# A change to a kernel

A Trainium2 kernel in raw Bass. Each change is traced through the code before it is run; then its result is given, and at the end why.

## The inputs

From the reference program:

~~~python
D_MODEL = 2048
BATCH = 1
SEQ = 256
DEPTH = 2
MIX_WIDTH = D_MODEL
N_MIXERS = 4
GROUP_WIDTH = MIX_WIDTH // N_MIXERS
FN_HEADS = 4
FN_HEAD_DIM = GROUP_WIDTH // FN_HEADS
S5_GROUP_CH = 16
S5_GROUPS = GROUP_WIDTH // S5_GROUP_CH
S5_STATE = 64
HEAD_DIM = 128
ATT_HEADS = GROUP_WIDTH // HEAD_DIM
KV_HEADS = ATT_HEADS // 2
Q_BLOCK = 128
GRID_W = 64
ROPE_THETA = 10000.0
AXIS_ROT_DIM = HEAD_DIM // 2
RW_HEAD_DIM = 64
RW_HEADS = GROUP_WIDTH // RW_HEAD_DIM
RW_DECAY_LORA = 32
RW_AICL_LORA = 32
RW_GATE_LORA = 96
RW_GN_EPS = 64e-5
PEER_HEADS = 8
PEER_KEY_DIM = 128
PEER_HALF = PEER_KEY_DIM // 2
PEER_N_KEYS = 128
PEER_EXPERTS = PEER_N_KEYS * PEER_N_KEYS
PEER_TOPK = 16
PEER_CHUNK = 128
NORM_EPS = 1e-6
COL_SIZES = (GROUP_WIDTH, GROUP_WIDTH, ATT_HEADS * HEAD_DIM, KV_HEADS * HEAD_DIM,
             KV_HEADS * HEAD_DIM, GROUP_WIDTH, GROUP_WIDTH, GROUP_WIDTH, GROUP_WIDTH)
PROJ_WIDTH = sum(COL_SIZES)
kernel_name = 'hymba_style_hybrid_encoder_peer'
~~~

The reference program's inputs, by name, type and shape:

~~~text
x: float32 [1, 256, 2048]
norm_mix: float32 [2, 2048]
w_in: float32 [2, 2048, 4096]
fourier_w: float32 [2, 512, 512]
s5_lam_re: float32 [2, 2, 32, 64]
s5_lam_im: float32 [2, 2, 32, 64]
s5_log_step: float32 [2, 2, 32]
s5_b_re: float32 [2, 2, 32, 64, 16]
s5_b_im: float32 [2, 2, 32, 64, 16]
s5_c_re: float32 [2, 2, 32, 16, 64]
s5_c_im: float32 [2, 2, 32, 16, 64]
s5_d: float32 [2, 32, 16]
s5_w_glu: float32 [2, 512, 512]
attn_q_norm: float32 [2, 128]
attn_k_norm: float32 [2, 128]
rwkv_mu: float32 [2, 4, 2, 512]
rwkv_w0: float32 [2, 2, 512]
rwkv_w1: float32 [2, 2, 512, 32]
rwkv_w2: float32 [2, 2, 32, 512]
rwkv_a0: float32 [2, 2, 512]
rwkv_a1: float32 [2, 2, 512, 32]
rwkv_a2: float32 [2, 2, 32, 512]
rwkv_g1: float32 [2, 512, 96]
rwkv_g2: float32 [2, 96, 512]
rwkv_k_k: float32 [2, 512]
rwkv_k_a: float32 [2, 512]
rwkv_r_k: float32 [2, 8, 64]
rwkv_ln_w: float32 [2, 512]
rwkv_ln_b: float32 [2, 512]
branch_norm: float32 [2, 2048]
w_out: float32 [2, 2048, 2048]
norm_ffn: float32 [2, 2048]
peer_w_query: float32 [2, 2048, 1024]
peer_sub_keys: float32 [2, 8, 2, 128, 64]
peer_u: float32 [2, 16384, 2048]
peer_v: float32 [2, 16384, 2048]
~~~

## The kernel

This version passes the check below. Parts that the changes do not touch are left out, as marked.

~~~python
import math
from contextlib import ExitStack
import numpy as np
import concourse.bass as bass
from concourse import mybir
P = 128
F32 = mybir.dt.float32
U32 = mybir.dt.uint32
ALU = mybir.AluOpType
ACT = mybir.ActivationFunctionType
AX = mybir.AxisListType
DEPTH, SEQ, D = 2, 256, 2048
TB = SEQ // P
KT = D // P
GW = 512
GT = GW // P
# ... lines 17 to 19 left out
HEAD = 128
SCALE = HEAD ** -0.5
S5P, S5C, S5G = 64, 16, 32
CH = 32
NCH = SEQ // CH
# ... lines 25 to 40 stand in the diff
                  ("r_k", 4), ("ln_w", 4), ("ln_b", 4), ("branch", 16), ("s5_d", 4), ("q_norm", 1), ("k_norm", 1)):
    ROWS[_name] = (sum(n for _, n in ROWS.values()), _n)
NROWS = sum(n for _, n in ROWS.values())
assert NROWS <= P
MIX_TABLES = ("rot", "cos", "sin", "dft_ch", "dft_seq")
def constants(mixing):
    p = np.arange(P)[:, None]
    q = np.arange(P)[None, :]
    parts = {"ident": p == q, "ones": np.ones((P, P)), "heads": p // RH == q // RH}
# ... lines 50 to 54 left out
    parts["cos"] = np.tile(np.cos(ang).T, (2, 1))
    parts["sin"] = np.tile(np.sin(ang).T, (2, 1))
# ... lines 57 to 60 left out
    parts["dft_seq"] = np.concatenate([np.cos(sq), -np.sin(sq)], 2).reshape(P, TB * 2 * SEQ)
    s16, s32 = p // 16 == q // 16, p // CH == q // CH
    parts["m16U"], parts["m16L"] = s16 & (q > p), s16 & (q < p)
    parts["mXU"], parts["mXL"] = s32 & ~s16 & (q > p), s32 & ~s16 & (q < p)
    parts["m32U"], parts["m32L"] = s32 & (q > p), s32 & (q < p)
# ... lines 66 to 71 stand in the diff
    parts["eps_kk"] = np.full((P, 1), 1e-12)
    parts["eps_gn"] = np.full((P, 1), 64e-5)
    parts = {k: v for k, v in parts.items() if (k in MIX_TABLES) == mixing}
    where, at = {}, 0
    for k, v in parts.items():
        where[k] = (at, at + v.shape[1])
        at += v.shape[1]
    return np.concatenate([np.asarray(v, np.float64) for v in parts.values()], 1).astype(np.float32), where
class Steps:
    def __init__(self, engine, own):
        self.engine, self.own, self.count = engine, own, {}
    def __call__(self, instruction, sem=None, wait=True):
        sem = self.own if sem is None else sem
        instruction.then_inc(sem, 1)
        self.count[sem.name] = self.count.get(sem.name, 0) + 1
        if wait:
            self.engine.wait_ge(sem, self.count[sem.name])
def build(nc, t, out):
    _, where = constants(False)
    whole = ExitStack()
    with whole:
        first_sem = []
        def sem(name):
            s = whole.enter_context(nc.semaphore(name))
            first_sem.append(s)
            return s
        def sb(stack, name, shape, dt=F32):
            return stack.enter_context(nc.sbuf_tensor(name, shape, dt))
        def ps(stack, name, shape, dt=F32):
            return stack.enter_context(nc.psum_tensor(name, shape, dt))
        x = sb(whole, "x", [P, TB, D])
# ... lines 103 to 121 stand in the diff
            ycT = sb(rw, "ycT", [P, 16, SEQ])
            low = nc.sbuf_base
            rwT = sb(rw, "rwT", [P, 16, SEQ])
            mix = ExitStack()
            mixT = sb(mix, "mixT", [P, 16, SEQ])
            mixers(nc, t, layer, sem, sb, ps, c, col, x, pcol, mus, mixT, rwT, ycT)
            mix.close()
            arena = sb(rw, "arena", [P, 9 * 1024])
            bank = ps(rw, "bank", [P, 8, 512])
            out_w = {"place": arena[:, 0:8192].rearrange("p (i k n) -> p i k n", i=2, k=HALF_K),
# ... lines 132 to 147 stand in the diff
                def _(sp):
                    for s in first_sem[kept:]:
                        sp.sem_clear(s)
        with nc.Block() as block:
            @block.sync
            def _(sp):
                sp.dma_start(out[0].rearrange("(b p) d -> p b d", p=P), x[:]).then_inc(stored, 16)
                sp.wait_ge(stored, 16)
# ... lines 156 to 161 left out
EL = 16
def mixers(nc, t, layer, sem, sb, ps, c, col, x, pcol, mus, mixT, rwT, ycT):
# ... lines 164 to 168 left out
    dve_own, act_own = sem("pj_dve"), sem("pj_act")
    raw_in, wglu_in, exp_ready, turn_mm, turn_out = [sem("s5_" + n) for n in ("raw_in", "wglu_in", "exp", "turn_mm",
                                                                             "turn_out")]
    table_ready, bu_mm, bu_used, x_ready, y_mm = [sem("s5_" + n) for n in ("table", "bu_mm", "bu_used", "x", "y_mm")]
    c_ready, pre_ready, gelu_ready, glu_mm, glu_out = [sem("s5_" + n) for n in ("c", "pre", "gelu", "glu_mm", "glu_out")]
    w_four_in, unit_mm, unit_out, sq_ready = sem("at_w_in"), sem("at_mm"), sem("at_out"), sem("at_sq")
    qn_ready, rope_ready, max_ready, exps_ready, prob_ready = [sem("at_" + n) for n in ("qn", "rope", "max", "exp", "prob")]
    with ExitStack() as st:
        _, table_at = constants(True)
        tables = sb(st, "mix_tables", [P, table_at["dft_seq"][1]])
        def mt(name, a=None, b=None):
            lo, hi = table_at[name]
            return tables[:, lo if a is None else lo + a:hi if b is None else lo + b]
        rows = sb(st, "pj_rows", [P, P])
# ... lines 183 to 186 left out
        hT = sb(st, "pj_hT", [P, KT, SEQ])
# ... lines 188 to 193 left out
        table = sb(st, "s5_table", [P, 2, 2, 1024])
# ... lines 195 to 198 left out
        bank = ps(st, "pj_bank", [P, 8, 512])
# ... lines 200 to 204 left out
        left = pieces_at(8)
        assert PARTS * left == PARTS_BEFORE + PARTS_BATCH * 8 and left == len(PIECES) - 3
        flat = lambda a: a.rearrange("p h n -> p (h n)")
# ... lines 208 to 223 left out
        with nc.Block() as block:
            def rows_load(engine, which):
                for name, src in which:
# ... lines 227 to 230 left out
                    engine.dma_start(rows[a:a + n, :], r.rearrange("(n p) -> n p", p=P)).then_inc(rows_in, 16)
            @block.sync
            def _(sp):
                rows_load(sp, ROW_SRC)
                for i, name in enumerate(("s5_lam_re", "s5_lam_im")):
                    sp.dma_start(srow[32 * i:32 * i + 32, :],
                                 t[name][layer].rearrange("d (g e) p -> (d g) (e p)", e=2)).then_inc(rows_in, 16)
                sp.dma_start(ls2[64:96, :], t["s5_log_step"][layer].rearrange("d (g e) -> (d g) e", e=2))\
                    .then_inc(rows_in, 16)
                for n, u in enumerate(PIECES):
                    if n == 2:
                        for i, name in enumerate(("s5_b_re", "s5_b_im")):
                            sp.dma_start(raw[:, i].rearrange("p (q h) -> p q h", q=32),
                                         t[name][layer].rearrange("d (g e) p h -> (e p) (d g) h", e=2)).then_inc(raw_in, 16)
                        for i, name in enumerate(("s5_c_re", "s5_c_im")):
                            sp.dma_start(raw[:, 2 + i].rearrange("p (q n) -> p q n", q=8),
                                         t[name][layer].rearrange("d (q g) h p -> (g h) (d q) p", q=GT)).then_inc(raw_in, 16)
# ... lines 248 to 259 left out
            def _(pe):
                mmul, tr = nc.tensor.matmul, nc.tensor.transpose
# ... lines 262 to 275 left out
                def parts(first, count):
# ... lines 277 to 291 left out
                for u in range(8):
# ... lines 293 to 295 left out
                    for q in range(4):
                        j = d * 4 + q
                        src = bexp[part][:, 4 * j:4 * j + 4, :].rearrange("p a b -> p (a b)") if which == 0 \
# ... lines 299 to 669 left out
    V, src = nc.vector, rwT[:, 4 * kind + i, :]
# ... lines 671 to 687 left out
        mm = nc.tensor.matmul(bank[:, out_bank(n) + b, :], ycT[:, kh * HALF_K + k, b * P:b * P + P], out_w["place"][:, i % 2, k, :],
                              start=(kh == 0 and k == 0), stop=(kh == 1 and k == HALF_K - 1), skip_group_check=True)
    if last == TB * HALF_K:
        mm.then_inc(out_w["used"], 1)
def rwkv(nc, t, layer, sem, sb, bank, c, col, mus, rwT, ycT, arena, out_w):
# ... lines 693 to 697 left out
    def at(events, i, name):
        return i * len(events) + events.index(name) + 1
# ... lines 700 to 703 left out
    state_mm, out_mm, state_ready, y_ready = sem("rw_state_mm"), sem("rw_out_mm"), sem("rw_state"), sem("rw_y_ready")
    norm_sq, norm_mm, norm_root = sem("rw_norm_sq"), sem("rw_norm_mm"), sem("rw_norm_root")
    stat_mm, root_ready, sqd_ready = sem("rw_stat_mm"), sem("rw_root"), sem("rw_sqd")
    dve_own, act_own, sq_d_ready = sem("rw_dve_own"), sem("rw_act_own"), sem("rw_sq_d")
    Q = 2 * GT
    with ExitStack() as st:
# ... lines 710 to 713 left out
        low = sb(st, "rw_low", [P, SEQ])
# ... lines 715 to 723 left out
        sr, sk, sv, kk = [sb(st, f"rw_{n}", [P, SEQ]) for n in ("sr", "sk", "sv", "kkn")]
        kq = sb(st, "rw_kq", [P, SEQ])
        kd, kb, Pc, IP, Pe, D1, BH, KH, wend, BTc = [sb(st, f"rw_{n}", [P, 2, SEQ]) for n in
                                                     ("kd", "kb", "pc", "ip", "pe", "d1", "bh", "kh", "wend", "btc")]
# ... lines 728 to 745 left out
        flat = lambda a: a.rearrange("p a s -> p (a s)")
# ... lines 747 to 750 left out
        with nc.Block() as block:
            @block.sync
            def _(sp):
                for d in range(2):
                    sp.dma_start(w1[:, :, 32 * d:32 * d + 32], t["rwkv_w1"][layer, d].rearrange("(k p) n -> p k n", p=P))\
                        .then_inc(w_in, 16)
                    sp.dma_start(w1[:, :, 64 + 32 * d:96 + 32 * d],
                                 t["rwkv_a1"][layer, d].rearrange("(k p) n -> p k n", p=P)).then_inc(w_in, 16)
                sp.dma_start(g1[:], t["rwkv_g1"][layer].rearrange("(k p) n -> p k n", p=P)).then_inc(w_in, 16)
                for d in range(2):
                    sp.dma_start(w2[32 * d:32 * d + 32, :], t["rwkv_w2"][layer, d]).then_inc(up_in, 16)
                    sp.dma_start(w2[64 + 32 * d:96 + 32 * d, :], t["rwkv_a2"][layer, d]).then_inc(up_in, 16)
                sp.dma_start(g2[:], t["rwkv_g2"][layer]).then_inc(up_in, 16)
                sp.wait_ge(pe_ev, at(PE_EV, GT - 1, "gh1"))
                for i in range(EARLY + 2):
                    if i >= 2:
                        sp.wait_ge(out_w["used"], i - 1)
                    out_piece(nc, t, layer, out_w, sp, i)
# ... lines 769 to 1035 left out
            def _(dve):
# ... lines 1037 to 1108 left out
                for i in range(GT):
# ... lines 1110 to 1124 left out
                            do(V.tensor_tensor(mats["W"][:, d], mats["NT"][:, d],
                                               c("ident").unsqueeze(1).to_broadcast([P, 4, P]), ALU.add), wait=False)
# ... lines 1127 to 1139 left out
                            do(V.tensor_tensor(jk(mats["W"], d), bank[:, (0 if name == "w4" else 4) + d, :],
                                               jk(mats["W"], d), ALU.add), dve_ev, wait=False)
# ... lines 1142 to 1165 left out
                    for d in range(2):
                        pe(f"gh{d}")
                        dst = G[:, ::-1, 2 * i + d, :] if d else G[:, :, 2 * i + d, :]
                        src = bank[:, 2:6, 0:256].rearrange("p q (b n) -> p b q n", b=TB)[:, :, :, 0:RH]
# ... lines 1170 to 1198 left out
                for k in range(12, KT):
                    do(V.scalar_tensor_tensor(ycT[:, k, :], ycT[:, k, :], col("branch", k), rstd_d[:], ALU.mult, ALU.mult),
                       wait=(k == KT - 1))
def query_piece(nc, t, layer, query, engine, h):
    engine.dma_start(query["w"][:, h % WRING], t["peer_w_query"][layer][:, h * P:(h + 1) * P]
                     .rearrange("(k p) n -> p k n", p=P)).then_inc(query["w_in"][h % WRING], 16)
def query_products(nc, query, bank, hT, h, first, last):
    for k in range(first, last):
        mm = nc.tensor.matmul(bank[:, h % 2, 0:SEQ], query["w"][:, h % WRING, k, :], hT[k // 4][:, k % 4, :], start=(k == 0),
                              stop=(k == KT - 1), skip_group_check=True)
    return mm
def route(nc, t, layer, sem, sb, bank, c, col, x, ycT, hT, query, out_w):
    small_in, x_added, turn_mm = sem("rt_small_in"), sem("rt_x"), sem("rt_turn_mm")
    sums_ready, sum_ready, rms_ready = sem("rt_sums"), sem("rt_sum"), sem("rt_rms")
    hT_ready, sk_mm, sk_out = sem("rt_hT"), sem("rt_sk_mm"), sem("rt_sk_out")
    dve_own, act_own = sem("rt_dve"), sem("rt_act")
    with ExitStack() as st:
        sk, skT, rms, squares = query["sk"], query["skT"], query["rms"], query["squares"]
        ssq = sb(st, "rt_ssq", [P, 2, 4])
        with nc.Block() as block:
            @block.sync
            def _(sp):
                sp.dma_start(sk[:], t["peer_sub_keys"][layer].rearrange("h e k d -> k h e d")).then_inc(small_in, 16)
                for i in range(EARLY + 2, len(OUT_PIECES)):
                    sp.wait_ge(out_w["used"], i - 1)
                    out_piece(nc, t, layer, out_w, sp, i)
                for h in range(WRING):
                    query_piece(nc, t, layer, query, sp, h)
            @block.tensor
            def _(pe):
                tr = nc.tensor.transpose
                def turn(g):
                    pe.wait_ge(x_added, 2 * g + 2)
# ... lines 1232 to 1236 left out
                for i in range(EARLY, len(OUT_PIECES)):
                    if i == len(OUT_PIECES) - 2:
                        pe.wait_ge(small_in, 16)
                        pe.wait_ge(x_added, 2)
# ... lines 1241 to 1250 left out
                pe.wait_ge(query["w_in"][0], 16)
# ... lines 1252 to 1257 left out
            def _(act):
                do = Steps(act, act_own)
                A = nc.scalar
                for g in range(4):
                    if g == 2:
                        act.wait_ge(sk_mm, 1)
                        for i in range(2):
                            do(A.copy(skT[:, 4 * i:4 * i + 4].rearrange("p h k -> p (h k)"), bank[:, 6 + i, :]), sk_out)
                    for b in range(TB):
                        act.wait_ge(x_added, 2 * g + b + 1)
                        do(A.activation(squares[:], x[:, b, g * GW:(g + 1) * GW], ACT.Square,
                                        accum_out=ssq[:, b, g:g + 1]), sums_ready)
                act.wait_ge(sum_ready, 1)
                do(A.activation(rms[:, 1], rms[:, 0], ACT.Sqrt, scale=1.0 / D, bias=c("eps")), rms_ready)
            @block.vector
            def _(dve):
                do = Steps(dve, dve_own)
                V = nc.vector
                def turned(g):
                    dve.wait_ge(turn_mm, g + 1)
                    a = 6 if g == 3 else out_bank(g)
                    do(V.tensor_tensor(hT[g].rearrange("p k (b s) -> p b k s", b=TB),
                                       bank[:, a:a + 2, :].rearrange("p b (k s) -> p b k s", k=4),
                                       col("norm_ffn", 4 * g, 4).unsqueeze(1).unsqueeze(3).to_broadcast([P, TB, 4, P]),
                                       ALU.mult), hT_ready)
                for g in range(4):
                    if g == 3:
                        turned(0)
                        turned(1)
                    dve.wait_ge(out_w["used"], 5 + g)
                    for b in range(TB):
                        xs = x[:, b, g * GW:(g + 1) * GW]
                        do(V.tensor_tensor(xs, bank[:, out_bank(g) + b, :], xs, ALU.add), x_added)
                turned(2)
                turned(3)
                dve.wait_ge(sums_ready, 8)
# ... lines 1294 to 1300 stand in the diff
    best_ready, exp_ready, picks_ready, picks_mm, picks_out = [sem("ex_" + n) for n in ("best", "exp", "picks", "picks_mm",
# ... lines 1302 to 1329 stand in the diff
                def u_tile(i, slot, free):
                    if free is not None:
                        sp.wait_ge(tile_mm, free)
                    sp.dma_start(ring[:, slot, :], t["peer_uT"][layer, i].rearrange("p k e -> p (k e)"))\
                        .then_inc(tile_in[slot], 16)
# ... lines 1335 to 1338 left out
                for h in range(WRING, PEER_H):
                    sp.wait_ge(q_mm, h - WRING + 1)
# ... lines 1341 to 1350 left out
                for i in range(ahead):
                    v_tile(i, (TILES + i) % SLOTS, TILES + i + 1 - SLOTS)
                with sp.Fori(0, (TILES - ahead) // SLOTS) as lap:
                    for e in range(SLOTS):
# ... lines 1355 to 1360 stand in the diff
                def scores(h):
                    pe.wait_ge(q_out, h + 1)
                    if h:
                        pe.wait_ge(score_out, 2 * h)
# ... lines 1365 to 1370 left out
                for h in range(PEER_H):
                    pe.wait_ge(query["w_in"][h % WRING], 16 * (h // WRING + 1))
                    query_products(nc, query, bank, hT, h, 0 if h else 12, KT).then_inc(q_mm, 1)
                    if h == 4:
# ... lines 1375 to 1377 left out
                        mm.then_inc(rms_mm, 1)
                    if h != 1:
                        scores(max(h - 1, 0))
                scores(PEER_H - 1)
                def tile(j):
# ... lines 1383 to 1434 stand in the diff
                def scores_out(h):
                    act.wait_ge(score_mm, h + 1)
                    for b in range(TB):
                        A.activation(score[:, b * PEER_H + h], bank[:, 2:4, b * P:b * P + P], ACT.Copy,
                                     scale=query["rms"][:, 2, b:b + 1]).then_inc(score_out, 1)
                for h in range(PEER_H):
                    act.wait_ge(q_mm, h + 1)
                    A.copy(qT[:, h % 2, :], bank[:, h % 2, 0:SEQ]).then_inc(q_out, 1)
                    if h != 1:
                        scores_out(max(h - 1, 0))
# ... lines 1445 to 1479 stand in the diff
                V = nc.vector
                def top16(values, out_v, out_i):
                    rest = left[:, 0:values.shape[-1]]
                    do(V.max(out_v[:, 0:8], values))
# ... lines 1484 to 1487 left out
                def find(b, h):
                    dve.wait_ge(score_out, 2 * h + 2)
                    for i in range(2):
                        top16(score[:, b * PEER_H + h, i, :], top_v[:, i, :], top_i[:, i, :])
                    do(V.tensor_copy(top_f[:], top_i[:]), wait=False)
                    two = [P, TOPK, TOPK]
                    do(V.tensor_tensor(cand[:], top_v[:, 0].unsqueeze(2).to_broadcast(two),
                                       top_v[:, 1].unsqueeze(1).to_broadcast(two), ALU.add))
                    raw = picks[:, b, 2, h, :]
                    top16(cand[:].rearrange("p i j -> p (i j)"), raw, pos[:])
                    do(V.tensor_scalar(half_u[:, 0], pos[:], 4, None, ALU.logical_shift_right), wait=False)
                    do(V.tensor_scalar(half_u[:, 1], pos[:], 15, None, ALU.bitwise_and))
                    do(V.tensor_copy(half_f[:], half_u[:]))
                    three = [P, 2, TOPK, TOPK]
                    do(V.tensor_tensor(hot[:], half_f[:].unsqueeze(3).to_broadcast(three),
                                       c("iota", 0, TOPK).unsqueeze(1).unsqueeze(1).to_broadcast(three), ALU.is_equal))
                    do(V.tensor_tensor(hot[:], hot[:], top_f[:].unsqueeze(2).to_broadcast(three), ALU.mult))
                    do(V.tensor_reduce(picks[:, b, 0:2, h, :], hot[:], AX.X, ALU.add))
                def over_best(b):
                    g = picks[:, b, 2]
                    do(V.tensor_tensor(best[:, b], g, g[:, :, 0:1].to_broadcast([P, PEER_H, TOPK]), ALU.subtract), best_ready,
# ... lines 1509 to 1519 stand in the diff
                        V.tensor_scalar(hot2[:, g % 2, i, :], c("iota"), picksT[:, 1, n:n + 1], None, ALU.is_equal)
# ... lines 1521 to 1569 stand in the diff
        "branch_norm", "w_out", "norm_ffn", "peer_w_query", "peer_sub_keys", "peer_u", "peer_v"]
def kernel(**inputs):
# ... lines 1572 to 1578 stand in the diff
    t = {n[3:]: nc.dram_tensor(n, a.shape, mybir.dt.from_np(a.dtype), kind="ExternalInput").ap() for n, a in arrays.items()}
    out = nc.dram_tensor("out_x", (1, SEQ, D), F32, kind="ExternalOutput").ap()
    build(nc, t, out)
    r = run_bass_kernel_spmd(nc, [arrays], core_ids=[0])
    return r.results[0]["out_x"]
~~~

## The check

Each version is built for the chip and then run in the instruction-level simulator with its race detector on. The run must end, and the outputs must be finite and agree with the reference within bounds. A version can fail by a data race, a semaphore race, a deadlock, NaN or inf, wrong values, a read of memory that it has not written, or a refusal by the build. The simulator fills memory that was never written with NaN and refuses most reads of bytes that still belong to an earlier tile.

## Change 1, to the kernel above

~~~diff
--- before.py
+++ after.py
@@ -25,16 +25,24 @@
 CPB = P // CH
 RH = 64
 PEER_H, KEYS, TOPK = 8, 128, 16
+EXPERTS = KEYS * KEYS
 HALF_K = 8
 WRING = 3
 TILES = KEYS
 SLOTS = 3
+RING = 4
+SET, SETS, STEPS = 32, 3, 32
+DENSE = SEQ - SET * SETS
+ROWS_IN = SETS * 2 * STEPS
 GROUP = 4
-GROUPS = SEQ // GROUP
-FIRST = 60
-A_BANKS = (4, 5, 6)
-G_BANKS = (7, 0, 1)
-OUT_BANKS = (0, 1, 2, 3, 7, 6, 4, 5)
+GROUPS = DENSE // GROUP
+FIRST = 64
+BEFORE = 30
+WIDEN_0, EXPS_1, WIDEN_1, FOLD_0 = 2, 16, 90, 114
+WIDEN_2, FOLD_1, FOLD_1_AT = 36, 80, 152
+A_BANKS = (4, 5, 3)
+G_BANKS = (0, 1, 2)
+OUT_BANKS = (0, 1, 2, 3, 4, 5)
 T_A, T_B, T_Q, T_K, T_V, T_R, T_RK, T_RV, T_RZ = 0, 4, 8, 12, 14, 16, 20, 24, 28
 ROWS = {}
 for _name, _n in (("norm_mix", 16), ("norm_ffn", 16), ("mu", 32), ("w0", 8), ("a0", 8), ("k_k", 4), ("k_a", 4),
@@ -66,6 +74,7 @@
     parts["m32Ui"], parts["m32Li"] = s32 & (q >= p), s32 & (q <= p)
     parts["ident64"] = (p % RH) == np.arange(RH)[None, :]
     parts["iota"] = np.tile(np.arange(KEYS)[None, :], (P, 1))
+    parts["fold"] = (p % SET) == np.arange(SET)[None, :]
     parts["even"] = (p // S5C) % 2 == 0
     parts["odd"] = (p // S5C) % 2 == 1
     parts["eps"] = np.full((P, 1), NORM_EPS)
@@ -103,19 +112,24 @@
         consts = sb(whole, "consts", [P, where["eps_gn"][1]])
         pcol = sb(whole, "pcol", [P, NROWS])
         mus = sb(whole, "mus", [P, 16])
+        layer_base = sb(whole, "layer_base", [P, 1])
         def c(name, a=None, b=None):
             lo, hi = where[name]
             return consts[:, lo if a is None else lo + a:hi if b is None else lo + b]
         def col(name, i=0, n=1):
             at = ROWS[name][0] + i
             return pcol[:, at:at + n]
-        loaded, stored = sem("loaded"), sem("stored")
+        loaded, base_set, stored = sem("loaded"), sem("base_set"), sem("stored")
         with nc.Block() as block:
             @block.sync
             def _(sp):
                 sp.dma_start(consts[:], t["consts"]).then_inc(loaded, 16)
                 sp.dma_start(x[:], t["x"][0].rearrange("(b p) d -> p b d", p=P)).then_inc(loaded, 16)
                 sp.wait_ge(loaded, 32)
+            @block.vector
+            def _(dve):
+                dve.memset(layer_base[:], 0.0).then_inc(base_set, 1)
+                dve.wait_ge(base_set, 1)
         kept = len(first_sem)
         with nc.Fori(0, DEPTH) as layer:
             rw = ExitStack()
@@ -132,16 +146,15 @@
                      "in": [sem(f"out_w_in{i}") for i in range(2)], "used": sem("out_w_used")}
             rwkv(nc, t, layer, sem, sb, bank, c, col, mus, rwT, ycT, arena, out_w)
             KB = 1024
-            W = nc.alloc_sbuf_tensor_at("ex_W", [P, TILES, SEQ], F32, offset=low)
-            under = sb(rw, "under_W", [P, (low + 128 * KB - nc.sbuf_base) // 4])
-            at = lambda name, shape, kb, dt=F32: nc.alloc_sbuf_tensor_at(name, shape, dt, offset=int(low + kb * KB))
-            query = {"w": at("query_w", [P, WRING, KT, P], 52), "skT": at("skT", [P, PEER_H, KEYS], 76),
-                     "sk": at("rt_sk", [P, PEER_H, 2, KEYS // 2], 80), "squares": at("rt_squares", [P, GW], 84),
+            W = nc.alloc_sbuf_tensor_at("ex_W", [P, TILES, DENSE], F32, offset=low)
+            sb(rw, "under_W", [P, (low + 80 * KB - nc.sbuf_base) // 4])
+            at = lambda name, shape, kb: nc.alloc_sbuf_tensor_at(name, shape, F32, offset=low + kb * KB)
+            query = {"w": at("query_w", [P, WRING, KT, P], 56), "skT": at("skT", [P, PEER_H, KEYS], 4),
+                     "sk": at("rt_sk", [P, PEER_H, 2, KEYS // 2], 0), "squares": at("rt_squares", [P, GW], 8),
                      "rms": sb(rw, "rms", [P, 3, TB]), "w_in": [sem(f"query_in{i}") for i in range(WRING)]}
-            score = at("score", [P, TB * PEER_H, 2, KEYS], 112)
             hT = [ycT[:, 4 * g:4 * g + 4] for g in range(4)]
             route(nc, t, layer, sem, sb, bank, c, col, x, ycT, hT, query, out_w)
-            experts(nc, t, layer, sem, sb, at, bank, c, x, hT, score, query, W)
+            experts(nc, t, layer, sem, sb, bank, c, x, hT, query, W, low, layer_base)
             rw.close()
             with nc.Block() as block:
                 @block.sync
@@ -1294,7 +1307,9 @@
                 do(V.tensor_reduce(rms[:, 0], ssq[:], AX.X, ALU.add), sum_ready)
                 dve.wait_ge(rms_ready, 1)
                 do(V.reciprocal(rms[:, 2], rms[:, 1]))
-def experts(nc, t, layer, sem, sb, at, bank, c, x, hT, score, query, W):
+def served(j):
+    return BEFORE + max(j - FIRST + 1, 0) * 9 // 10
+def experts(nc, t, layer, sem, sb, bank, c, x, hT, query, W, low, layer_base):
     q_mm, q_out, score_mm, score_out = [sem("ex_" + n) for n in ("q_mm", "q_out", "score_mm", "score_out")]
     rms_wide, rms_mm, h_scaled = sem("ex_rms_wide"), sem("ex_rms_mm"), sem("ex_h_scaled")
     tile_in, tile_mm, tile_out = [sem(f"ex_tile_in{i}") for i in range(SLOTS)], sem("ex_tile_mm"), sem("ex_tile_out")
@@ -1302,28 +1317,45 @@
                                                                                      "picks_out")]
     hot_ready, gates_mm, gates_put, gates_times, tile_times = [sem("ex_" + n) for n in ("hot", "gates_mm", "gates_put",
                                                                                       "gates_times", "tile_times")]
-    out_mm, x_added, dve_own = sem("ex_out_mm"), sem("ex_x_added"), sem("ex_dve")
+    four_ready, rows_ready, place_free, dots_ready, gelu_ready, sums_ready = [sem("ex_" + n) for n in ("four", "rows", "place_free", "dots",
+                                                                                          "gelu", "sums")]
+    row_in = [sem(f"ex_row_in{i}") for i in range(RING)]
+    wide_mm, wide_out, fold_mm, fold_added = [sem("ex_" + n) for n in ("wide_mm", "wide_out", "fold_mm", "fold_added")]
+    out_mm, out_out, back_mm, x_added, dve_own = [sem("ex_" + n) for n in ("out_mm", "out_out", "back_mm", "x_added", "dve")]
     with ExitStack() as st:
+        at = lambda name, shape, kb, dt=F32: nc.alloc_sbuf_tensor_at(name, shape, dt, offset=int(low + kb * 1024))
+        qT, wide = at("ex_qT", [P, 2, SEQ], 10), at("ex_rms_w", [P, TB, P], 12)
+        score = at("score", [P, TB * PEER_H, 2, KEYS], 40)
         ring = sb(st, "ex_tile", [P, SLOTS, KT * P])
-        picksT = sb(st, "ex_picksT", [P, 3, SEQ])
+        place = sb(st, "ex_row", [P, RING, D])
+        h_wide = sb(st, "ex_h_wide", [P, D])
+        four = sb(st, "ex_four", [P, 4, P])
+        scratch = nc.sbuf_base
+        sums = sb(st, "ex_sums", [P, D])
         hot1 = sb(st, "ex_hot1", [P, 2, GROUP, KEYS])
+        before_hot = nc.sbuf_base
         hot2 = sb(st, "ex_hot2", [P, 2, GROUP, KEYS])
-        act_w = sb(st, "ex_gelu", [P, 2, SEQ])
-        qT = at("ex_qT", [P, 2, SEQ], 86)
-        wide = at("ex_rms_w", [P, TB, P], 88)
-        left = at("ex_left", [P, 256], 90)
-        cand = at("ex_cand", [P, TOPK, TOPK], 91)
-        hot = at("ex_match", [P, 2, TOPK, TOPK], 92)
-        picks = at("ex_picks", [P, TB, 3, PEER_H, TOPK], 94)
-        small = 97
-        top_v = at("ex_top_v", [P, 2, TOPK], small)
-        top_i = at("ex_top_i", [P, 2, TOPK], small + 0.125, U32)
-        top_f = at("ex_top_f", [P, 2, TOPK], small + 0.25)
-        pos = at("ex_pos", [P, TOPK], small + 0.375, U32)
-        half_u = at("ex_half_u", [P, 2, TOPK], small + 0.5, U32)
-        half_f = at("ex_half_f", [P, 2, TOPK], small + 0.625)
-        best = at("ex_best", [P, TB, PEER_H, TOPK], 99)
-        total = at("ex_total", [P, TB, 2, PEER_H], small + 0.75)
+        act_w = sb(st, "ex_gelu", [P, 2, DENSE])
+        picksT = sb(st, "ex_picksT", [P, 3, DENSE])
+        rows = sb(st, "ex_rows", [P, SETS, STEPS], U32)
+        share_w = sb(st, "ex_share", [P, SETS, STEPS])
+        dot, dot_gelu = sb(st, "ex_dot", [P, STEPS]), sb(st, "ex_dot_gelu", [P, STEPS])
+        weight = sb(st, "ex_weight", [P, STEPS])
+        over = lambda name, shape, kb, dt=F32: nc.alloc_sbuf_tensor_at(name, shape, dt, offset=int(scratch + kb * 1024))
+        left, cand = over("ex_left", [P, 256], 0), over("ex_cand", [P, TOPK, TOPK], 1)
+        hot = over("ex_match", [P, 2, TOPK, TOPK], 2)
+        rows_f = over("ex_rows_f", [P, PEER_H, TOPK], 4)
+        top_v = over("ex_top_v", [P, 2, TOPK], 5)
+        top_i = over("ex_top_i", [P, 2, TOPK], 5.125, U32)
+        top_f = over("ex_top_f", [P, 2, TOPK], 5.25)
+        pos = over("ex_pos", [P, TOPK], 5.375, U32)
+        half_u = over("ex_half_u", [P, 2, TOPK], 5.5, U32)
+        half_f = over("ex_half_f", [P, 2, TOPK], 5.625)
+        total = over("ex_total", [P, TB, 2, PEER_H], 5.75)
+        picks = nc.alloc_sbuf_tensor_at("ex_picks", [P, TB, 3, PEER_H, TOPK], F32, offset=before_hot)
+        best = nc.alloc_sbuf_tensor_at("ex_best", [P, TB, PEER_H, TOPK], F32, offset=before_hot + 3072)
+        outT = W[:, 0:KT, :]
+        tables = [t[n].rearrange("l e d -> (l e) d") for n in ("peer_u", "peer_v")]
         with nc.Block() as block:
             @block.sync
             def _(sp):
@@ -1355,6 +1387,17 @@
                         v_tile(lap * SLOTS + (ahead + e), e, lap * SLOTS + (TILES + ahead + e + 1 - SLOTS))
                 for i in range(ahead + (TILES - ahead) // SLOTS * SLOTS, TILES):
                     v_tile(i, (TILES + i) % SLOTS, TILES + i + 1 - SLOTS)
+            @block.gpsimd
+            def _(pool):
+                pool.wait_ge(rows_ready, SETS * 4)
+                for n in range(ROWS_IN):
+                    s, table, step = n // (2 * STEPS), n // STEPS % 2, n % STEPS
+                    if n >= RING:
+                        pool.wait_ge(place_free, n - RING + 1)
+                    nc.gpsimd.indirect_dma_start(
+                        out=place[:, n % RING, :], out_offset=None, in_=tables[table][:, :],
+                        in_offset=bass.IndirectOffsetOnAxis(ap=rows[:, s, step:step + 1], axis=0))\
+                        .then_inc(row_in[n % RING], 16)
             @block.tensor
             def _(pe):
                 mmul, tr = nc.tensor.matmul, nc.tensor.transpose
@@ -1383,52 +1426,96 @@
                     pe.wait_ge(tile_in[j % SLOTS], 16 * (j // SLOTS + 1))
                     if j >= len(A_BANKS):
                         pe.wait_ge(tile_out, j - len(A_BANKS) + 1)
-                    o = bank[:, A_BANKS[j % len(A_BANKS)], 0:SEQ]
+                    elif j == 2:
+                        pe.wait_ge(score_out, TB * PEER_H)
+                    o = bank[:, A_BANKS[j % len(A_BANKS)], 0:DENSE]
                     for k in range(KT):
                         if j == 0 and k % 4 == 0:
                             pe.wait_ge(h_scaled, k // 4 + 1)
-                        mm = mmul(o, ring[:, j % SLOTS, k * P:k * P + P], hT[k // 4][:, k % 4, :], start=(k == 0),
+                        mm = mmul(o, ring[:, j % SLOTS, k * P:k * P + P], hT[k // 4][:, k % 4, 0:DENSE], start=(k == 0),
                                   stop=(k == KT - 1))
                     mm.then_inc(tile_mm, 1)
                 def gates(g):
                     pe.wait_ge(hot_ready, g + 1)
                     if g >= len(G_BANKS):
                         pe.wait_ge(gates_times, g - len(G_BANKS) + 1)
-                        pe.wait_ge(gates_put, g - len(G_BANKS) + 1)
                     for i in range(GROUP):
                         mm = mmul(bank[:, G_BANKS[g % len(G_BANKS)], i * KEYS:i * KEYS + KEYS], hot2[:, g % 2, i, :],
                                   hot1[:, g % 2, i, :], start=(i == 0), stop=True, skip_group_check=True)
                     mm.then_inc(gates_mm, 1)
+                def widen(s, g):
+                    pe.wait_ge(four_ready, 4 * s + g + 1)
+                    if g >= 2:
+                        pe.wait_ge(wide_out, 4 * s + g - 1)
+                    elif s == 1:
+                        pe.wait_ge(*((picks_out, 1), (wide_out, 4))[g])
+                    elif s == 2:
+                        pe.wait_ge(fold_added, 3 + g)
+                    for k in range(4):
+                        mm = tr(bank[:, 6 + g % 2, k * P:k * P + P], four[:, k, :], c("ident"))
+                    mm.then_inc(wide_mm, 1)
+                def fold(s):
+                    pe.wait_ge(sums_ready, s + 1)
+                    r = slice(SET * (s + 1), SET * (s + 2))
+                    for n in range(4):
+                        if n >= 2:
+                            pe.wait_ge(fold_added, 4 * s + n - 1)
+                        elif s < 2:
+                            pe.wait_ge(wide_out, (7, 11)[s] + n)
+                        else:
+                            pe.wait_ge(fold_added, 7 + n)
+                        mmul(bank[r, 6 + n % 2, :], c("fold"), sums[:, n * GW:n * GW + GW], start=True, stop=True)\
+                            .then_inc(fold_mm, 1)
                 for j in range(TILES):
+                    if 0 <= j - WIDEN_0 < 4:
+                        widen(0, j - WIDEN_0)
                     if j == FIRST - 2:
                         pe.wait_ge(picks_ready, TB)
+                        pe.wait_ge(wide_out, 3)
                         for i in range(3):
                             for b in range(TB):
-                                mm = tr(bank[:, 2 + i // 2, (i % 2 * TB + b) * P:(i % 2 * TB + b + 1) * P],
-                                        picks[:, b, i].rearrange("p h k -> p (h k)"), c("ident"))
+                                n = min(P, DENSE - b * P)
+                                mm = tr(bank[:, 6, i * DENSE + b * P:i * DENSE + b * P + n],
+                                        picks[0:n, b, i].rearrange("p h k -> p (h k)"), c("ident")[0:n, 0:n])
                         mm.then_inc(picks_mm, 1)
                     if 0 <= j - FIRST < GROUPS:
                         gates(j - FIRST)
+                    if 0 <= j - WIDEN_1 < 4:
+                        widen(1, j - WIDEN_1)
+                    if j == FOLD_0:
+                        fold(0)
                     tile(j)
-                pe.wait_ge(picks_out, 2)
                 pe.wait_ge(gates_times, GROUPS)
-                pe.wait_ge(gates_put, GROUPS)
                 for j in range(TILES):
                     i = TILES + j
                     pe.wait_ge(tile_in[i % SLOTS], 16 * (i // SLOTS + 1))
                     if j >= FIRST:
                         pe.wait_ge(tile_times, j - FIRST + 1)
-                    for b in range(TB):
-                        for n in range(4):
-                            at_ = OUT_BANKS[4 * b + n]
-                            if j == 0 and at_ in A_BANKS:
-                                pe.wait_ge(tile_out, TILES)
-                            mm = mmul(bank[:, at_, :], W[:, j, b * P:b * P + P], ring[:, i % SLOTS, n * GW:n * GW + GW],
-                                      start=(j == 0), stop=(j == TILES - 1))
-                            if j == TILES - 1:
-                                mm.then_inc(out_mm, 1)
+                    if 0 <= j - WIDEN_2 < 4:
+                        widen(2, j - WIDEN_2)
+                    if j == FOLD_1:
+                        fold(1)
+                    for m in range(KT):
+                        at_, lo = OUT_BANKS[m // 3], m % 3 * DENSE
+                        if j == 0 and m % 3 == 0 and at_ in A_BANKS:
+                            pe.wait_ge(tile_out, TILES)
+                        mm = mmul(bank[:, at_, lo:lo + DENSE], ring[:, i % SLOTS, m * P:m * P + P], W[:, j, :],
+                                  start=(j == 0 and m % 3 == 0), stop=(j == TILES - 1), skip_group_check=True)
+                        if j == TILES - 1 and (m % 3 == 2 or m == KT - 1):
+                            mm.then_inc(out_mm, 1)
                     if j < TILES - 1:
                         mm.then_inc(tile_mm, 1)
+                fold(2)
+                for n in range(2 * 4):
+                    g, b = divmod(n, 2)
+                    count = min(P, DENSE - b * P)
+                    pe.wait_ge(out_out, max((4 * g + 3) // 3, n % 6 if n < 6 else 0) + 1)
+                    if n >= 6:
+                        pe.wait_ge(x_added, n - 5)
+                    for k in range(4):
+                        mm = tr(bank[0:count, OUT_BANKS[n % 6], k * P:k * P + P], outT[:, 4 * g + k, b * P:b * P + count],
+                                c("ident"))
+                    mm.then_inc(back_mm, 1)
             @block.scalar
             def _(act):
                 A = nc.scalar
@@ -1445,35 +1532,66 @@
                 scores_out(PEER_H - 1)
                 def tile(j):
                     act.wait_ge(tile_mm, j + 1)
-                    a = bank[:, A_BANKS[j % len(A_BANKS)], 0:SEQ]
-                    n = min(max(j - FIRST + 1, 0) * GROUP, SEQ)
+                    a = bank[:, A_BANKS[j % len(A_BANKS)], 0:DENSE]
+                    n = min(max(j - FIRST + 1, 0) * GROUP, DENSE)
                     if n:
                         if j >= FIRST + 2:
                             act.wait_ge(tile_times, j - FIRST - 1)
                         last = A.activation(act_w[:, j % 2, 0:n], a[:, 0:n], ACT.Gelu)
-                    if n < SEQ:
-                        last = A.activation(W[:, j, n:SEQ], a[:, n:SEQ], ACT.Gelu)
+                    if n < DENSE:
+                        last = A.activation(W[:, j, n:DENSE], a[:, n:DENSE], ACT.Gelu)
                     last.then_inc(tile_out, 1)
                 def exps(b):
-                    act.wait_ge(best_ready, b + 1)
+                    act.wait_ge(best_ready, 2 - b)
                     A.activation(picks[:, b, 2].rearrange("p h k -> p (h k)"), best[:, b].rearrange("p h k -> p (h k)"),
                                  ACT.Exp).then_inc(exp_ready, 1)
+                def four_times(s, g):
+                    a = DENSE + SET * s
+                    A.copy(four[:].rearrange("p k (q s) -> p k q s", q=4),
+                           hT[g][:, :, a:a + SET].unsqueeze(2).to_broadcast([P, 4, 4, SET])).then_inc(four_ready, 1)
+                def widened(s, g):
+                    if s and g == 0:
+                        act.wait_ge(dots_ready, s)
+                    act.wait_ge(wide_mm, 4 * s + g + 1)
+                    A.copy(h_wide[:, g * GW:g * GW + GW], bank[:, 6 + g % 2, :]).then_inc(wide_out, 1)
+                    if g < 3:
+                        four_times(s, g + 1)
+                def weigh(s):
+                    act.wait_ge(dots_ready, s + 1)
+                    A.activation(dot_gelu[:], dot[:], ACT.Gelu).then_inc(gelu_ready, 1)
                 for j in range(TILES):
-                    if j == FIRST // 2:
+                    if j == EXPS_1:
+                        exps(1)
+                    if j == FIRST - 4:
                         exps(0)
                     if j == FIRST - 2:
-                        exps(1)
                         act.wait_ge(picks_mm, 1)
-                        for i in range(2):
-                            n = 2 - i
-                            A.copy(picksT[:, 2 * i:2 * i + n].rearrange("p a s -> p (a s)"), bank[:, 2 + i, 0:n * SEQ])\
-                                .then_inc(picks_out, 1)
+                        A.copy(picksT[:].rearrange("p a s -> p (a s)"), bank[:, 6, 0:3 * DENSE]).then_inc(picks_out, 1)
                     g = j - FIRST
                     if 0 <= g < GROUPS:
                         act.wait_ge(gates_mm, g + 1)
                         src = bank[:, G_BANKS[g % len(G_BANKS)], :].rearrange("p (c e) -> p e c", c=GROUP)
                         A.copy(W[:, j:TILES, GROUP * g:GROUP * g + GROUP], src[:, j:TILES, :]).then_inc(gates_put, 1)
+                    for s, first in enumerate((WIDEN_0, WIDEN_1)):
+                        if j == first - 1:
+                            if s == 0:
+                                act.wait_ge(h_scaled, 4)
+                            four_times(s, 0)
+                        if 0 <= j - first < 4:
+                            widened(s, j - first)
                     tile(j)
+                    if served(j - 1) < STEPS <= served(j):
+                        weigh(0)
+                weigh(1)
+                four_times(2, 0)
+                for g in range(4):
+                    widened(2, g)
+                weigh(2)
+                for i in range(6):
+                    act.wait_ge(out_mm, i + 1)
+                    n = min(3, KT - 3 * i)
+                    A.copy(outT[:, 3 * i:3 * i + n, :].rearrange("p a s -> p (a s)"), bank[:, OUT_BANKS[i], 0:n * DENSE])\
+                        .then_inc(out_out, 1)
             @block.vector
             def _(dve):
                 do = Steps(dve, dve_own)
@@ -1509,11 +1627,26 @@
                        wait=False)
                 def share(b):
                     g = picks[:, b, 2]
-                    dve.wait_ge(exp_ready, b + 1)
+                    dve.wait_ge(exp_ready, 2 - b)
                     do(V.tensor_reduce(total[:, b, 0], g, AX.X, ALU.add))
                     do(V.reciprocal(total[:, b, 1], total[:, b, 0]))
                     do(V.tensor_tensor(g, g, total[:, b, 1].unsqueeze(2).to_broadcast([P, PEER_H, TOPK]), ALU.mult),
-                       picks_ready, wait=False)
+                       picks_ready)
+                own = lambda s: slice(SET * (s + 1), SET * (s + 2))
+                quarter = lambda q: slice(SET * q, SET * q + SET)
+                def rows_of():
+                    do(V.scalar_tensor_tensor(rows_f[:], picks[:, 1, 0], float(KEYS), picks[:, 1, 1], ALU.mult, ALU.add))
+                    flat = rows_f[:].rearrange("p h k -> p (h k)")
+                    for s in range(SETS):
+                        for q in range(4):
+                            V.tensor_scalar(rows[quarter(q), s, :], flat[own(s), STEPS * q:STEPS * q + STEPS],
+                                            layer_base[own(s), :], None, ALU.add).then_inc(rows_ready, 1)
+                def shares_of():
+                    flat = picks[:, 1, 2].rearrange("p h k -> p (h k)")
+                    for s in range(SETS):
+                        for q in range(4):
+                            do(V.tensor_copy(share_w[quarter(q), s, :], flat[own(s), STEPS * q:STEPS * q + STEPS]),
+                               wait=(s == SETS - 1 and q == 3))
                 def one_hot(g):
                     for i in range(GROUP):
                         n = GROUP * g + i
@@ -1521,49 +1654,92 @@
                         mm = V.tensor_scalar(hot1[:, g % 2, i, :], c("iota"), picksT[:, 0, n:n + 1],
                                              picksT[:, 2, n:n + 1], ALU.is_equal, ALU.mult)
                     mm.then_inc(hot_ready, 1)
+                def serve(n):
+                    s, table, step = n // (2 * STEPS), n // STEPS % 2, n % STEPS
+                    row = place[:, n % RING, :]
+                    if step == 0 and table == 0:
+                        dve.wait_ge(wide_out, 4 * s + 4)
+                    if step == 0 and table == 1:
+                        dve.wait_ge(gelu_ready, s + 1)
+                        do(V.tensor_tensor(weight[:], dot_gelu[:], share_w[:, s, :], ALU.mult))
+                        if s:
+                            dve.wait_ge(fold_mm, 4 * s)
+                    dve.wait_ge(row_in[n % RING], 16 * (n // RING + 1))
+                    if table == 0:
+                        V.tensor_tensor_reduce(out=row, in0=row, in1=h_wide[:], scale=1.0, scalar=0.0, op0=ALU.mult,
+                                               op1=ALU.add, accum_out=dot[:, step:step + 1]).then_inc(place_free, 1)
+                    elif step == 0:
+                        V.tensor_scalar(sums[:], row, weight[:, 0:1], None, ALU.mult).then_inc(place_free, 1)
+                    else:
+                        dve.wait_ge(place_free, n)
+                        V.scalar_tensor_tensor(sums[:], row, weight[:, step:step + 1], sums[:], ALU.mult, ALU.add)\
+                            .then_inc(place_free, 1)
+                    if step == STEPS - 1:
+                        dve.wait_ge(place_free, n + 1)
+                        dve.sem_inc(sums_ready if table else dots_ready, 1)
+                def fold_add(s):
+                    for n in range(4):
+                        dve.wait_ge(fold_mm, 4 * s + n + 1)
+                        xs = x[own(s), 1, n * GW:n * GW + GW]
+                        V.tensor_tensor(xs, bank[own(s), 6 + n % 2, :], xs, ALU.add).then_inc(fold_added, 1)
                 for b in range(TB):
                     do(V.tensor_copy(wide[:, b, :], query["rms"][:, 2, b:b + 1].to_broadcast([P, P])),
                        rms_wide if b else None, wait=False)
-                find(0, 0)
-                dve.wait_ge(rms_mm, 1)
-                dve.wait_ge(q_mm, PEER_H)
-                for g in range(4):
-                    do(V.tensor_tensor(hT[g], hT[g], bank[:, 7, 0:SEQ].unsqueeze(1).to_broadcast([P, 4, SEQ]), ALU.mult),
-                       h_scaled, wait=False)
-                for h in range(1, PEER_H):
-                    find(0, h)
-                over_best(0)
                 for h in range(PEER_H):
                     find(1, h)
+                    if h == 4:
+                        dve.wait_ge(rms_mm, 1)
+                        dve.wait_ge(q_mm, PEER_H)
+                        for g in range(4):
+                            do(V.tensor_tensor(hT[g], hT[g], bank[:, 7, 0:SEQ].unsqueeze(1).to_broadcast([P, 4, SEQ]),
+                                               ALU.mult), h_scaled, wait=False)
+                over_best(1)
+                rows_of()
+                for h in range(PEER_H):
+                    find(0, h)
                     if h == 3:
-                        share(0)
-                over_best(1)
-                share(1)
-                dve.wait_ge(picks_out, 2)
+                        share(1)
+                        shares_of()
+                    for n in range(2 * h, 2 * h + 2):
+                        serve(n)
+                over_best(0)
+                for n in range(2 * PEER_H, served(FIRST - 1)):
+                    serve(n)
+                share(0)
+                dve.wait_ge(picks_out, 1)
                 one_hot(0)
                 one_hot(1)
-                def tile(j):
-                    n = min((j - FIRST + 1) * GROUP, SEQ)
+                for j in range(FIRST, TILES):
+                    g = j - FIRST
+                    if g < GROUPS:
+                        dve.wait_ge(gates_put, g + 1)
+                        dve.wait_ge(tile_out, j)
+                        src = bank[:, G_BANKS[g % len(G_BANKS)], :].rearrange("p (c e) -> p e c", c=GROUP)
+                        w = W[:, 0:j, GROUP * g:GROUP * g + GROUP]
+                        V.tensor_tensor(w, w, src[:, 0:j, :], ALU.mult).then_inc(gates_times, 1)
+                    n = min((g + 1) * GROUP, DENSE)
                     dve.wait_ge(tile_out, j + 1)
                     V.tensor_tensor(W[:, j, 0:n], W[:, j, 0:n], act_w[:, j % 2, 0:n], ALU.mult).then_inc(tile_times, 1)
-                for g in range(GROUPS):
-                    j = FIRST + g
-                    dve.wait_ge(gates_put, g + 1)
-                    dve.wait_ge(tile_out, j)
-                    src = bank[:, G_BANKS[g % len(G_BANKS)], :].rearrange("p (c e) -> p e c", c=GROUP)
-                    w = W[:, 0:j, GROUP * g:GROUP * g + GROUP]
-                    V.tensor_tensor(w, w, src[:, 0:j, :], ALU.mult).then_inc(gates_times, 1)
-                    tile(j)
                     if g + 2 < GROUPS:
                         one_hot(g + 2)
-                for j in range(FIRST + GROUPS, TILES):
-                    tile(j)
-                for b in range(TB):
-                    for n in range(4):
-                        dve.wait_ge(out_mm, 4 * b + n + 1)
-                        xs = x[:, b, n * GW:n * GW + GW]
-                        do(V.tensor_tensor(xs, bank[:, OUT_BANKS[4 * b + n], :], xs, ALU.add), x_added, wait=False)
-                dve.wait_ge(x_added, 2 * 4)
+                    if j == FOLD_0 + 2:
+                        fold_add(0)
+                    for n in range(served(j - 1), served(j)):
+                        serve(n)
+                for n in range(served(TILES - 1), ROWS_IN):
+                    if n == FOLD_1_AT:
+                        fold_add(1)
+                    serve(n)
+                fold_add(2)
+                for n in range(2 * 4):
+                    g, b = divmod(n, 2)
+                    count = min(P, DENSE - b * P)
+                    dve.wait_ge(back_mm, n + 1)
+                    xs = x[0:count, b, g * GW:g * GW + GW]
+                    V.tensor_tensor(xs, bank[0:count, OUT_BANKS[n % 6], :], xs, ALU.add).then_inc(x_added, 1)
+                V.tensor_scalar(layer_base[:], layer_base[:], float(EXPERTS), None, ALU.add).then_inc(x_added, 1)
+                dve.wait_ge(x_added, 2 * 4 + 1)
+                dve.wait_ge(fold_added, 4 * SETS)
 _INS = ["x", "norm_mix", "w_in", "fourier_w", "s5_lam_re", "s5_lam_im", "s5_log_step", "s5_b_re", "s5_b_im", "s5_c_re",
         "s5_c_im", "s5_d", "s5_w_glu", "attn_q_norm", "attn_k_norm", "rwkv_mu", "rwkv_w0", "rwkv_w1", "rwkv_w2", "rwkv_a0",
         "rwkv_a1", "rwkv_a2", "rwkv_g1", "rwkv_g2", "rwkv_k_k", "rwkv_k_a", "rwkv_r_k", "rwkv_ln_w", "rwkv_ln_b",
@@ -1572,7 +1748,7 @@
     import concourse.bacc as bacc
     from concourse.bass_utils import run_bass_kernel_spmd
     nc = bacc.Bacc("TRN2", target_bir_lowering=False, num_devices=1)
-    arrays = {f"in_{n}": np.ascontiguousarray(inputs[n]) for n in _INS if n != "peer_u"}
+    arrays = {f"in_{n}": np.ascontiguousarray(inputs[n]) for n in _INS}
     u = np.asarray(inputs["peer_u"]).reshape(DEPTH, TILES, KEYS, KT, P)
     arrays["in_peer_uT"] = np.ascontiguousarray(u.transpose(0, 1, 4, 3, 2))
     arrays["in_consts"], arrays["in_mix_tables"] = constants(False)[0], constants(True)[0]
~~~

### Trace

1. Hunks in order.
   - Constants: DENSE = 256-96 = 160, GROUPS = 40, FIRST = 64; A_BANKS (4,5,3), G_BANKS (0,1,2), six OUT_BANKS; FOLD_0 = 114; new constant `fold` of 32 columns.
   - build: `layer_base`, `base_set`; W shrinks to 80 KiB; `query` buffers move inside it.
   - experts: `served`, new semaphores, `place`, `h_wide`, `four`, `sums`, overlays in `sums` and `hot2`.
   - Pool: 192 indirect gathers through `row_in` and `place_free`.
   - PE: bank 3 for tile 2, 160-column gates, `widen`, `fold`, transposed output.
   - ACT: `exps` reordered, `four_times`, `widened`, `weigh`, `outT`.
   - DVE: block 1 before block 0, `rows_of`, `serve`, `fold_add`, new tail.
   - Host: `peer_u` becomes an input.

2. Space, in bytes. x 16384; constants 384+768+256+64+128+32+5 = 1637 columns, 6548; pcol at most 512; mus 64; layer_base 4; ycT 16384; W 81920; rms 24. Experts: ring 24576, place 32768, h_wide 8192, four 2048, sums 8192, hot1 and hot2 8192, act_w 1280, picksT 1920, six small tensors 1152, together 88320. The total is about 210160, against about 208 KiB (the Trainium skill's SBUF page: 224 KiB less 16 KiB scratch). It fits by about 2.7 KB. The earlier phases grow by about 132 bytes and their sizes are partly left out.

3. Do aliases inside W collide? A W row is 640 bytes. sk 0-4 KiB, skT 4-8, squares 8-10, qT 10-12, wide 12-13, score 40-56, query w 56-80. score starts at 40960 = 64 × 640, exactly row FIRST. ACT first touches rows 64 and up at j = 64, after `act.wait_ge(picks_mm, 1)` at j = 62, and PE's transposes wait `picks_ready, TB`, which follows every `find`. That line closes it. The place half of arena (16-48 KiB) is read only in rwkv and route, before score is written.

4. Do overlays collide? `total` ends at 5.875 KiB of the 8 KiB in sums. sums is first written by serve(32); served(63) = 30, so that is after `share(0)`. picks 3072 + best 1024 = 4096 fill hot2; `dve.wait_ge(picks_out, 1)` precedes one_hot(0). Closed.

5. Operands. `rows_of` takes flat and layer_base both from own(s), one quadrant, and writes quarter(q); values stay below 32768, exact in fp32. layer_base is set in the first block. Are the gathers ordered? They wait `rows_ready, 12`, which is 3 × 4 increments, and for n ≥ 4 `place_free, n - 3`. Each ring slot has its own semaphore, and DVE waits 16*(n//4+1). Closed.

6. Banks 6 and 7. widen(1,0) waits picks_out; widen(1,1) waits wide_out 4; fold(0) n=0,1 wait wide_out 7 and 8; widen(2,0..1) wait fold_added 3 and 4; fold(1) waits 11 and 12; fold(2) waits fold_added 7 and 8. Each is the previous reader of its bank. The picks transposes fill 480 columns of bank 6, after wide_out 3.

7. Gates. The `gates_put` waits were removed from PE. DVE's gates_times comes after `dve.wait_ge(gates_put, g + 1)`, so the remaining wait covers both readers. In the output stage three 160-column groups share a bank with `start` only at m%3 == 0. By the PSUM page the first clears the bank's bits and the other two overwrite at j = 0, so the sums are right.

8. Serving pace. serve(31) runs at DVE j = 66 (served(66) = 32), and ACT's weigh(0) follows tile(66). serve(32) at j = 67 waits gelu_ready 1: reachable. serve(64) at j = 102 waits wide_out 8, met by ACT at j = 93. serve(63) falls at j = 101, so sums_ready is 1 before PE reaches fold(0) at 114. No cycle here.

9. fold(0) against fold_add(0): can PE get through all four products at j = 114? PE code is `if j == FOLD_0: fold(0)` and then `tile(j)`. In fold, n = 0 and n = 1 wait wide_out 7 and 8 and issue. n = 2 hits `pe.wait_ge(fold_added, 4 * s + n - 1)`, which is fold_added ≥ 1. At that point PE has issued tiles 0..113, so tile_mm can reach 114 and no more.

10. Who raises fold_added? Only `fold_add` on DVE. For s = 0 it stands under `if j == FOLD_0 + 2`, that is DVE trip j = 116. Before that line, the same trip has `dve.wait_ge(tile_out, j + 1)`, tile_out ≥ 117; trip 114 already asks for 115. tile_out is incremented once per ACT `tile(j)`, after `act.wait_ge(tile_mm, j + 1)`. For ACT tile(114) that is tile_mm ≥ 115.

11. The cycle: PE in fold(0) n=2 waits for DVE's fold_add(0); DVE at j = 114 waits tile_out 115; ACT at j = 114 waits tile_mm 115; tile_mm 115 comes from PE's tile(114), which stands after fold(0) in program order. Could another increment help? fold_add(1) and fold_add(2) are later still on DVE. tile_mm is otherwise incremented only by the v products, later on PE. PE's waits are in its stream, so no later matmul passes them. Nothing breaks the cycle, on any schedule.

12. Remaining places. fold(1) at v tile 80 needs fold_add(1), which DVE runs in its tail at n = 152; serve(128) there waits wide_out 12, supplied by widen(2) at v tiles 36..39, before 80. That one is free. fold(2) and the transposes back run against tail loops with matching counts (out_out 6, back_mm 8, x_added 9).

13. Weighing. Space, aliases and bank order hold in the printed lines; nothing printed points to a race or refusal earlier. The stop at PE trip 114 is certain in the first layer: PE, ACT and DVE wait on each other for ever. The forecast is a deadlock.

Verdict before the run: it deadlocks (chance of passing: 3 in 100).

### Result

The version deadlocked.

~~~text
DeadlockException: Deadlock detected!
simulate(): machine quiescent with 25 timeline(s) still parked — deadlock:
  core 0 I-11194: parked on SemWait { wait: SyncWait { sync_type: semaphore, id: 198, ant_name: Some("ex_tile_mm"), wait_mode: sem_ge_imm, wait_value: Some(115), wait_reg: None }, receive_overhead_ns: 4 }
  core 0 I-12721: parked on SemWait { wait: SyncWait { sync_type: semaphore, id: 199, ant_name: Some("ex_tile_out"), wait_mode: sem_ge_imm, wait_value: Some(115), wait_reg: None }, receive_overhead_ns: 7 }
  core 0 I-13335: parked on SemWait { wait: SyncWait { sync_type: semaphore, id: 198, ant_name: Some("ex_tile_mm"), wait_mode: sem_ge_reg, wait_value: None, wait_reg: Some("SP_tmp_4750") }, receive_overhead_ns: 0 }
[cut]
~~~

## Trying a fix

Steps 9 to 11 found it: the printed `ex_tile_mm` 115 is ACT's wait, `ex_tile_out` 115 DVE's in trip 114; PE's line is cut. `if j == FOLD_0 + 2` sets it off: fold_add(0) must start before DVE needs tile 114, hence trip 113.

~~~diff
--- before.py
+++ after.py
@@ -1723,5 +1723,5 @@
                     if g + 2 < GROUPS:
                         one_hot(g + 2)
-                    if j == FOLD_0 + 2:
+                    if j == FOLD_0 - 1:
                         fold_add(0)
                     for n in range(served(j - 1), served(j)):
~~~

DVE trip 113 needs only tile_out 114, supplied before PE's fold(0). PE issues two products, DVE reads them and raises fold_added, PE issues the other two, then tile(114). sums_ready comes from serve(63) at trip 101, so it is already there. fold(1) and fold(2) recount without a cycle, and bank order is unchanged. The remaining risk is a race or wrong value in the tail, the output stage or the second layer, none of which this run reached. Chance of passing: 82 in 100.

The patched version deadlocked.

~~~text
DeadlockException: Deadlock detected!
simulate(): machine quiescent with 12 timeline(s) still parked — deadlock:
  The program has branches, so an instruction said to be still to come may never run.
  Core 0: PL is stuck at I-5299 (DMACopy, kernel.py:1397): it waits for descriptor-ring space: Sem217 is 448 and must be >= 1216.
  Core 0: DVE is stuck at I-12855 (EventSemaphore, just before kernel.py:1675): ex_row_in1 (Sem217) is 448 and must be >= 464. PL I-4853 (DMACopy, kernel.py:1397) adds 16 on each pass of its loop, and PL is stuck in that loop at I-5299; 47 more instructions would add to it.
  Core 0: SP is stuck at I-13342 (FusedRegOps, just before kernel.py:1369): ex_tile_mm (Sem198) is 208 and must be >= 209. PE I-58
~~~

### A second try, on top of the first

The first fault is gone: `ex_tile_mm` is now 208, in the v products. Another one shows that it hid. PL is PL's own gather at `ex_row_in1`: 448 present, 1216 wanted for ring space. A layer makes 192 / 4 = 48 gathers per slot, 768 counts; 1216 = 768 + 448. So the ring space appears to be counted over both layers, while `for s in first_sem[kept:]` with `sp.sem_clear(s)` zeroed the semaphore between them. DVE's 464 is slot 1's 29th gather, n = 113, never issued. SP's line is cut; its 209 likely follows from PE standing in fold(1). The change set this off with gathers on cleared semaphores. A repair must keep all four `row_in` counts: create them before `kept`, and add 768 per layer to DVE's wait.

~~~diff
--- before.py
+++ after.py
@@ -121,4 +121,5 @@
             return pcol[:, at:at + n]
         loaded, base_set, stored = sem("loaded"), sem("base_set"), sem("stored")
+        row_in = [sem(f"ex_row_in{i}") for i in range(RING)]
         with nc.Block() as block:
             @block.sync
@@ -155,5 +156,5 @@
             hT = [ycT[:, 4 * g:4 * g + 4] for g in range(4)]
             route(nc, t, layer, sem, sb, bank, c, col, x, ycT, hT, query, out_w)
-            experts(nc, t, layer, sem, sb, bank, c, x, hT, query, W, low, layer_base)
+            experts(nc, t, layer, sem, sb, bank, c, x, hT, query, W, low, layer_base, row_in)
             rw.close()
             with nc.Block() as block:
@@ -1310,5 +1311,5 @@
 def served(j):
     return BEFORE + max(j - FIRST + 1, 0) * 9 // 10
-def experts(nc, t, layer, sem, sb, bank, c, x, hT, query, W, low, layer_base):
+def experts(nc, t, layer, sem, sb, bank, c, x, hT, query, W, low, layer_base, row_in):
     q_mm, q_out, score_mm, score_out = [sem("ex_" + n) for n in ("q_mm", "q_out", "score_mm", "score_out")]
     rms_wide, rms_mm, h_scaled = sem("ex_rms_wide"), sem("ex_rms_mm"), sem("ex_h_scaled")
@@ -1320,5 +1321,4 @@
     four_ready, rows_ready, place_free, dots_ready, gelu_ready, sums_ready = [sem("ex_" + n) for n in ("four", "rows", "place_free", "dots",
                                                                                           "gelu", "sums")]
-    row_in = [sem(f"ex_row_in{i}") for i in range(RING)]
     wide_mm, wide_out, fold_mm, fold_added = [sem("ex_" + n) for n in ("wide_mm", "wide_out", "fold_mm", "fold_added")]
     out_mm, out_out, back_mm, x_added, dve_own = [sem("ex_" + n) for n in ("out_mm", "out_out", "back_mm", "x_added", "dve")]
@@ -1665,5 +1665,5 @@
                         if s:
                             dve.wait_ge(fold_mm, 4 * s)
-                    dve.wait_ge(row_in[n % RING], 16 * (n // RING + 1))
+                    dve.wait_ge(row_in[n % RING], layer * (16 * ROWS_IN // RING) + 16 * (n // RING + 1))
                     if table == 0:
                         V.tensor_tensor_reduce(out=row, in0=row, in1=h_wide[:], scale=1.0, scalar=0.0, op0=ALU.mult,
~~~

Without the clear, slot 1 reaches 1216 after its 28th gather of the second layer, so the ring wait is met. DVE's wait becomes layer * 768 plus the old count, the same kind of expression as SP's `lap * SLOTS` waits. The semaphore count and space stay. The risks are that DVE cannot use `layer` in a wait, and a wrong value or race in the unseen end of the second layer. Chance of passing: 77 in 100.

The patched version passed the check.

The run confirms the patch: both layers end, free of races, with values in bounds; it was not run on a chip. It cures both faults, keeping the gathers and the folds. Given up is the gap of two trips by which DVE was meant to go on past `fold(0)`. "A repair must keep all four `row_in` counts" says too much: keeping them suffices, and slots 0, 2 and 3 were not tried alone.

## Why change 1 failed

From the code: a wait must not stand in an engine's stream before work that the wait's supplier needs in order to supply it. Before the change no printed wait in PE's tile loop had a supplier that needed a later tile. A chip would hang too (not run): the debugging page lists unsatisfiable semaphore waits as a cause of hangs.

The second rule comes from the runs: a count that outlives a loop trip is not met if the trip clears its semaphore with `sem_clear` alone; a semaphore that the trip does not clear, as in the patch, suffices. Before the change the printed lines had no Pool gathers. That the ring wait counts over both layers is inferred from 1216 = 768 + 448 and from the pass. What a chip does with this second fault no run shows.

The trace in hindsight. The forecast was right, by the real cause. Steps 9 to 11 decided it; 114, 115, 116 and `fold_added` 1 all recount correctly.

Step 1: "160-column gates" is loose; a call of `gates` writes 4 blocks of 128 columns, while 160 is the width of `tile` and the number of W columns that the 40 groups cover. Step 2: "six small tensors" is false; rows, share_w, dot, dot_gelu and weight are five, and their 1152 bytes and the 210160 total stand.

Step 3: "place half" is loose; place takes 32 of the arena's 36 KiB, and its span of 16-48 KiB stands. Step 2's earlier phases rest on left-out lines. Step 5 closed the gathers too soon: its counts hold within one layer, but it did not follow `row_in` across `sp.sem_clear(s)`, where the second fault lay. Step 12's finding that `fold(1)` is free agrees with the code and with the patched version's pass.

To carry over. When a change inserts into one engine's loop a sequence that waits partway on another engine, find where the other engine's code for that increment stands, and check that it needs nothing which the first engine produces only after the wait. When it adds Pool gathers inside a loop, check also whether the loop clears their semaphores.
